# A change to a kernel

A Trainium2 kernel in raw Bass. Each change is traced through the code before it is run; then its result is given, and at the end why.

## The inputs

From the reference program:

~~~python
D_MODEL = 1024
BATCH = 1
SEQ = 512
DEPTH = 1
D_MIX = D_MODEL
D_POOL = D_MIX // 2
POOL_WINDOWS = (2, 4, 8, 16)
N_POOL_GROUPS = len(POOL_WINDOWS)
POOL_GROUP = D_POOL // N_POOL_GROUPS
D_SSM = D_MIX - D_POOL
SSM_GROUP = 16
N_SSM_GROUPS = D_SSM // SSM_GROUP
SSM_STATE = 64
N_DIR = 2
DT_MIN = 0.001
DT_MAX = 0.1
N_EXPERT_GROUPS = 4
EXPERTS_PER_GROUP = 8
TOP_K_IN_GROUP = 2
D_EXPERT = D_MODEL // 4
D_PLE = 256
RMS_EPS = 1e-6
kernel_name = 'hymba_pool_s5_hmoe_block'
F32 = jnp.float32
~~~

The reference program's inputs, by name, type and shape:

~~~text
x: float32 [1, 512, 1024]
p: float32 [1, 1, 512, 256]
g_mix: float32 [1, 1024]
w_in: float32 [1, 1024, 1024]
pool_w: float32 [1, 4, 128, 128]
pool_scale: float32 [1, 512]
ssm_a_re: float32 [1, 2, 32, 64]
ssm_a_im: float32 [1, 2, 32, 64]
ssm_log_dt: float32 [1, 2, 32]
ssm_b_re: float32 [1, 2, 32, 64, 16]
ssm_b_im: float32 [1, 2, 32, 64, 16]
ssm_c_re: float32 [1, 2, 32, 16, 64]
ssm_c_im: float32 [1, 2, 32, 16, 64]
ssm_d: float32 [1, 512]
glu_w: float32 [1, 512, 512]
glu_b: float32 [1, 512]
w_out: float32 [1, 1024, 1024]
g_ffn: float32 [1, 1024]
router_grp_w: float32 [1, 1024, 4]
router_grp_b: float32 [1, 4]
router_exp_w: float32 [1, 4, 1024, 8]
router_exp_b: float32 [1, 4, 8]
exp_w_gate: float32 [1, 4, 8, 1024, 256]
exp_w_up: float32 [1, 4, 8, 1024, 256]
exp_w_down: float32 [1, 4, 8, 256, 1024]
g_ple: float32 [1, 1024]
ple_gate_w: float32 [1, 1024, 1024]
ple_gate_b: float32 [1, 1024]
ple_proj_w: float32 [1, 256, 1024]
g_final: float32 [1024]
~~~

## The kernel

This version passes the check below. Parts that the changes do not touch are left out, as marked.

~~~python
from contextlib import ExitStack
import concourse.bass as bass
import numpy as np
from concourse import mybir
ALU = mybir.AluOpType
ACT = mybir.ActivationFunctionType
AX = mybir.AxisListType
F32 = mybir.dt.float32
I32 = mybir.dt.int32
P = 128
T = 512
DM = 1024
NT = T // P
KC = DM // P
# ... lines 15 to 29 left out
DPLE = 256
EPS = 1e-6
CAP = 64
# ... lines 33 to 36 left out
YBUF = 3
# ... lines 38 to 45 left out
def constants():
    ident = np.eye(P, dtype=np.float32)
# ... lines 48 to 50 left out
    for i, w in enumerate(WINDOWS):
# ... lines 52 to 60 left out
    half = (np.arange(P) // CAP).astype(np.float32)[:, None]
    place = np.broadcast_to((np.arange(P) % CAP).astype(np.float32), (P, P))
    return np.ascontiguousarray(np.concatenate([ident, tri, ones, edge, number, lower, pair, half, place], 1),
                                np.float32)
C_ID, C_TRI, C_ONE, C_EDGE, C_NUM, C_LOW, C_PAIR, C_HALF, C_PLACE, C_END = (
    0, 128, 256, 384, 448, 480, 488, 496, 497, 625)
def at(t, parts, off, dims):
    p0, p1 = parts
    width = t.shape[1]
    return bass.AP(t, p0 * width + off, [[width, p1 - p0]] + [list(d) for d in dims])
# ... lines 71 to 85 left out
def build(nc, A, out):
    ctx = ExitStack()
    with ctx:
# ... lines 89 to 94 left out
        ALL = (0, P)
# ... lines 96 to 98 left out
        big = sb("big", KC * DM)
        ut = sb("ut", KC * T)
        moe = sb("moe", 6144)
# ... lines 102 to 104 left out
        vec = sb("vec", 24 + 28)
# ... lines 106 to 118 left out
        bank = [ctx.enter_context(nc.psum_tensor(f"bank{k}", [P, 512], F32)) for k in range(8)]
        V_MIX, V_FFN, V_PLE, V_POOL, V_D, V_GLU, V_FB = 0, 8, 36, 24, 28, 32, 44
# ... lines 121 to 149 left out
        M_XT, M_SG, M_HT, M_Y, M_XG = 0, 2048, 2304, 2560, 4096
        Z_SSM, Z_POOL = 0, NB * T
        Q = {"oh": M_XG, "X1": M_XT + DM, "X30": M_XT + DM, "X31": M_XT + DM + NT * P}
# ... lines 153 to 179 left out
        ss_done, rms_root, rstd_done, turned_ps, ut_done = (
            sem(n) for n in ("ss_done", "rms_root", "rstd_done", "turned_ps", "ut_done"))
# ... lines 182 to 197 left out
        yd_done, zg_done, glu_ps, gate_done, cat_done, wo1_ps, h_done = (
            sem(n) for n in ("yd_done", "zg_done", "glu_ps", "gate_done", "cat_done", "wo1_ps", "h_done"))
# ... lines 200 to 214 left out
            sem(n) for n in ("comb", "ld_wple1", "gate_ps", "gate_in", "gate_sb", "gated", "fin_done"))
        stored, half_root = sem("stored"), sem("half_root")
        ident = at(cst, ALL, C_ID, [[1, P]])
        ident32 = at(cst, (0, 32), C_ID, [[1, 32]])
        B_PIN, B_TMP, B_WT = 2, 3, 4
        E_BANK = (6, 6, 6, 4)
        PS_A2, PS_T1, PS_T2 = 0, 4 * G, 6 * G
        K_BANK = (2, 1, 6, 7, 4, 5)
        Y_BANK, A_BANK, P_BANK = (0, 1, 2, 4), (5, 6, 7), (2, 4, 2, 4)
        YT_BANK, G_BANK = (3, 0, 5, 1), (2, 4, 7, 6)
        XO_CUT = (0, 12, 24, 36, 48, 58, NCH)
        ZP_ORDER, M_ORDER = (3, 2, 1, 0), (0, 2, 1, 3)
        def y_split(b):
            return (at(ring, ALL, R_Y + b // 2 * 2 * T + b % 2 * 4 * CH, [[CH, 4], [P, L], [1, CH]]),
                    at(bank[Y_BANK[b]], ALL, 0, [[P, 4], [CH, L], [1, CH]]))
        def es_rows(b, half, col, n):
            if b < 3:
                return at(moe, ALL, M_PT + half * 512 + col, [[1, n]])
            return at(zbuf, ALL, Z_POOL + half * PW_ + PAD + col, [[1, n]])
        PP_BANK = (0, 6)
        P_ROWS, P_PROJ = 19, (21, 23, 25, 27)
        H_BANK, LOG_BANK = (0, 2, 4, 2), (1, 3, 4, 2)
        ROOT3 = tuple(NT + t + 1 for t in range(NT))
        ROOT4 = tuple(2 * NT + t + 1 for t in range(NT))
        ORDER = [(0, 0), (0, 1)] + [x for e in range(NE - 1) for x in ((e + 1, 0), (e + 1, 1), (e, 2))] + [(NE - 1, 2)]
        SPOT, AFTER = list(range(NPIECE)), [None] * NPIECE
        for q in range(3 * NE):
            kept = (SPOT[q] in (10, 11) and q >= NPIECE) or (SPOT[q] in (16, 17) and q >= 52)
            if len(SPOT) < 3 * NE and not kept:
                SPOT.append(SPOT[q])
                AFTER.append(q)
        def place(e, k):
            i = SPOT[ORDER.index((e, k))]
            return ((ring, i * PIECE) if i < 12 else (big, (i - 12) * PIECE) if i < 16 else
                    (zbuf, (i - 16) * PIECE) if i < 18 else (h, (i - 18) * PIECE) if i < 20 else (ut, (i - 20) * PIECE))
        E_RN, E_SG, E_O = 2 * PIECE, 4 * PIECE, 2 * PIECE
        E_PPW, E_PIN, E_PPT = 10 * PIECE, 11 * PIECE, 11 * PIECE + NT * DPLE
        NA = NT - 1
        E_WPLE = (8 * PIECE, 0)
        O_SLOT, O_Y = 3 * PIECE, (NE - 3) % YBUF
        E_S = E_PIN
        M_GF, M_BP = 4096, 5120
# ... lines 257 to 264 left out
        def vcol(c):
            return at(vec, ALL, c, [[1, 1]])
# ... lines 267 to 283 left out
        def _(sp):
# ... lines 285 to 288 left out
            for j, done in ((0, ld_win0), (KC // 2, ld_winb)):
                sp.dma_start(at(big, ALL, j * DP, [[DP, KC // 2], [1, DP]]),
                             dr(A["w_in"], DP + j * P * DM, [[DM, P], [P * DM, KC // 2], [1, DP]])).then_inc(done, 16)
            for n, name in enumerate(("ssm_b_re", "ssm_b_im")):
# ... lines 293 to 296 left out
            for n, name in enumerate(("ssm_c_re", "ssm_c_im")):
# ... lines 298 to 301 left out
            for n, name in enumerate(("pool_scale", "ssm_d", "glu_b")):
                sp.dma_start(at(vrow, (4 * n, 4 * n + 4), 0, [[1, P]]),
                             dr(A[name], 0, [[P, 4], [1, P]])).then_inc(ld_craw, 16)
            sp.dma_start(at(vec, ALL, V_FFN, [[1, KC]]), dr(A["g_ffn"], 0, [[KC, P], [1, KC]])).then_inc(ld_craw, 16)
            sp.dma_start(at(vrow, (12, 20), 0, [[1, P]]), dr(A["g_ple"], 0, [[P, KC], [1, P]])).then_inc(ld_craw, 16)
            sp.dma_start(at(vrow, (20, 28), 0, [[1, P]]), dr(A["g_ffn"], 0, [[P, KC], [1, P]])).then_inc(ld_craw, 16)
            sp.dma_start(at(big, ALL, KC * DP, [[DP, KC], [1, DP]]),
                         dr(A["w_in"], 0, [[DM, P], [P * DM, KC], [1, DP]])).then_inc(ld_win1, 16)
            sp.wait_ge(turned_ps, KC)
# ... lines 311 to 332 left out
            for c in (2, 0):
                sp.dma_start(at(big, ALL, c * DM, [[DM, 2], [1, DM]]),
# ... lines 335 to 350 left out
            sp.dma_start(at(big, ALL, 4 * DM, [[DM, 4], [1, DM]]),
                         dr(A["w_out"], 4 * P * DM, [[DM, P], [P * DM, 4], [1, DM]])).then_inc(ld_wout1, 16)
            sp.wait_ge(y_ps, 1)
            sp.dma_start(at(ring, ALL, R_GLU, [[DP, 4], [1, DP]]),
                         dr(A["glu_w"], 0, [[DP, P], [P * DP, 4], [1, DP]])).then_inc(ld_glu, 16)
            weights(sp, 20)
            sp.wait_ge(y_ps, NB)
            for p in range(4):
                weights(sp, p)
            sp.wait_ge(yt_ps, NB)
            for p in range(4, 6):
                weights(sp, p)
            sp.wait_ge(wo0_ps, 2 * NT)
            for p in (12, 13, 17):
                weights(sp, p)
            sp.wait_ge(yd_done, NB)
            weights(sp, 16)
            sp.wait_ge(cat_done, NB)
            for p in range(6, 12):
# ... lines 370 to 376 stand in the diff
            sp.wait_ge(pick_lo, 1)
            weights(sp, 18)
            sp.wait_ge(v_stored[1], 32)
            sp.wait_ge(xT_ps, 2)
            weights(sp, 19)
            for p in range(NPIECE, 3 * NE):
                e, k = ORDER[AFTER[p]]
                if AFTER[p] == 34:
                    sp.wait_ge(gu_ps, 12)
                    sp.dma_start(at(ring, ALL, E_PIN, [[DPLE, NT], [1, DPLE]]),
                                 dr(A["p"], 0, [[DPLE, P], [P * DPLE, NT], [1, DPLE]])).then_inc(ld_ppw, 16)
                    sp.dma_start(at(ring, ALL, E_PPW, [[DM, 2], [1, DM]]),
                                 dr(A["ple_proj_w"], 0, [[DM, P], [P * DM, 2], [1, DM]])).then_inc(ld_ppw, 16)
                sp.wait_ge(gu_ps if k < 2 else dn_ps, e + 1)
                weights(sp, p)
            with sp.If(most(sp) > CAP):
                with sp.Fori(1, ROUNDS) as r:
                    with sp.Fori(0, NE) as e0:
# ... lines 395 to 403 left out
            def load_gate(half, first, n, done):
                sp.dma_start(at(ring, ALL, E_WPLE[half] + first * 512, [[512, n], [1, 512]]),
                             dr(A["ple_gate_w"], first * P * DM + half * 512, [[DM, P], [P * DM, n], [1, 512]])
                             ).then_inc(done, 16)
            def load_pairs(t):
                sp.dma_start(at(big, ALL, t * 2 * DM, [[1, 2 * DM]]),
# ... lines 410 to 445 left out
        def _(act):
# ... lines 447 to 452 left out
            def take(j, gain):
                act.activation(at(ut, ALL, j * T, [[1, T]]), bank[j][:, :], ACT.Copy, scale=vcol(gain + j)
                               ).then_inc(ut_done, 1)
# ... lines 456 to 472 left out
            for t in range(NT):
                x_squares(t)
                x_root(t)
                if t == 1:
                    act.wait_ge(c_ps, 1)
                    copy(at(vec, ALL, V_MIX, [[1, KC]]), at(bank[7], ALL, (NT - 1) * P, [[1, KC]]), early)
# ... lines 479 to 488 left out
            for j in range(KC):
                act.wait_ge(turned_ps, j + 1)
# ... lines 491 to 510 left out
            act.activation(at(vec, ALL, V_POOL, [[1, 28]]), bank[6][:, 0:28], ACT.Copy).then_inc(c_done, 1)
# ... lines 512 to 525 left out
            def es_out(b):
# ... lines 527 to 529 left out
                for half in range(2):
                    copy(es_rows(b, half, 0, 512), bank[E_BANK[b] + half][:, :], flat_sb)
            def kb_out():
# ... lines 533 to 535 left out
                copy(at(big, FWD, B_KB, kb), at(ring, FWD, R_BB, bb), kb_done)
                copy(at(big, BWD, B_KB + CH, kb), at(ring, BWD, R_BB, bb), kb_done)
                copy(at(big, ALL, B_KB + 2 * CH, kb), at(ring, ALL, R_BB, bb), kb_done)
# ... lines 539 to 614 left out
            wo0_out(5)
            xo_out(4)
            wo0_out(6)
            xo_out(5)
            for b in (0, 2):
                act.wait_ge(y_ps, b + 1)
                copy(*y_split(b), y_even)
            for i, m in enumerate(M_ORDER):
                act.wait_ge(yd_done, i + 1)
                act.activation(at(ring, ALL, R_ZG + m * T, [[1, T]]), at(ring, ALL, R_YC + m * T, [[1, T]]),
                               ACT.Gelu_apprx_tanh).then_inc(zg_done, 1)
                if i == 1:
                    wo0_out(7)
            warm(3, ACT.Sigmoid)
            for m in range(NB):
                act.wait_ge(glu_ps, m + 1)
                act.activation(at(ring, ALL, R_YC + m * T, [[1, T]]), bank[G_BANK[m]][:, :], ACT.Sigmoid,
                               bias=vcol(V_GLU + m)).then_inc(gate_done, 1)
# ... lines 633 to 639 stand in the diff
                act.wait_ge(flat_ps, NB + t + 1)
                copy(at(moe, (0, 100), M_PART + t * P, [[1, P]]), bank[H_BANK[t]][0:100, 0:P], flat_sb)
            for t in range(NA):
                act.wait_ge(h_done, 2 * (t + 1))
                mean_root(at(h, ALL, t * DM, [[1, DM]]), at(moe, ALL, M_XT, [[1, DM]]), S_SS2, t, ss_done)
                act.wait_ge(ss_done, NT + t + 1)
                act.activation(at(small, ALL, S_ROOT2 + t, [[1, 1]]), at(small, ALL, S_SS2 + t, [[1, 1]]), ACT.Sqrt,
                               bias=at(small, ALL, S_EPS, [[1, 1]]), scale=1.0 / DM).then_inc(rms_root, 1)
                scaled_rows(t)
                if t == 1:
                    part_out(0)
                    part_out(1)
            t = NA
# ... lines 653 to 659 stand in the diff
            act.activation(at(small, ALL, S_ROOT2 + t, [[1, 1]]), at(small, ALL, S_SS2 + t, [[1, 1]]), ACT.Sqrt,
                           bias=at(small, ALL, S_HALF, [[1, 1]]), scale=1.0 / DM).then_inc(rms_root, 1)
            scaled_rows(t)
            warm(5, ACT.Exp)
            act.wait_ge(d4_done, 1)
            act.activation(at(moe, ALL, Q["e4"], [[1, NT * 4]]), at(moe, ALL, Q["d4"], [[1, NT * 4]]), ACT.Exp
                           ).then_inc(ex_done, 1)
            act.wait_ge(d4_done, 2)
            act.activation(at(moe, ALL, Q["ex"], [[1, NT]]), at(moe, ALL, Q["df"], [[1, NT]]), ACT.Exp
                           ).then_inc(ex_done, 1)
            warm(6, ACT.Silu)
            def silu(e):
                act.wait_ge(gu_ps, e + 1)
                least(act, hg_sb, 2 * e)
                act.activation(at(moe, (0, CAP), M_SG, [[1, DE]]), at(bank[1 + e % 2], (0, CAP), 0, [[1, DE]]),
                               ACT.Silu).then_inc(sg_sb, 1)
            def y_out(e):
                act.wait_ge(dn_ps, e + 1)
# ... lines 678 to 692 left out
            for e in range(NE):
# ... lines 694 to 697 left out
                if e in P_PROJ:
                    for n in range(2):
                        pp_out(2 * P_PROJ.index(e) + n)
# ... lines 701 to 756 left out
        def _(dve):
            own = Chain(dve, dve_step)
            def tt(o, a, b, op):
                return dve.tensor_tensor(o, a, b, op)
# ... lines 761 to 768 left out
            def normalise(dst, base, t, col, first=0, n=KC):
                return dve.tensor_scalar(at(dst, ALL, base + t * DM + first * P, [[1, n * P]]),
                                         at(h, ALL, t * DM + first * P, [[1, n * P]]),
# ... lines 772 to 781 left out
            for first in (0, KC // 2):
                normalise(moe, M_XN, NT - 1, S_RS, first, KC // 2).then_inc(xn_done, 1)
# ... lines 784 to 892 left out
            own.do(dve.memset(at(big, FWD, B_KB + CH, kb), 0.0))
            own.settle()
            dve.memset(at(big, BWD, B_KB, kb), 0.0).then_inc(kb_done, 1)
# ... lines 896 to 911 left out
                dve.wait_ge(scan_b, n + 1)
            for n in range(NCH - 2):
                scan_step(n)
            a, b = XO_CUT[-2:]
            dve.tensor_copy(at(moe, BWD, M_XO + NCH - b, [[NCH, 2 * G], [1, b - a]]),
                            at(ring, BWD, R_X + 64 * (b - 1), [[1, 2 * G], [-64, b - a]])).then_inc(xo_bwd, 1)
            for b in (1, 3):
                dve.wait_ge(y_ps, b + 1)
                dve.tensor_copy(*y_split(b)).then_inc(y_odd, 1)
            for i, m in enumerate(M_ORDER):
                dve.wait_ge(yt_ps, i + 1)
                dve.scalar_tensor_tensor(at(ring, ALL, R_YC + m * T, [[1, T]]), at(zbuf, ALL, Z_SSM + m * T, [[1, T]]),
                                         vcol(V_D + m), bank[YT_BANK[m]][:, :], ALU.mult, ALU.add).then_inc(yd_done, 1)
            for m in range(NB):
                dve.wait_ge(gate_done, m + 1)
                tt(at(ut, ALL, (4 + m) * T, [[1, L], [L, NCH]]), at(ring, ALL, R_ZG + m * T, [[NCH, L], [1, NCH]]),
                   at(ring, ALL, R_YC + m * T, [[NCH, L], [1, NCH]]), ALU.mult).then_inc(cat_done, 1)
            def residual(n):
# ... lines 930 to 935 stand in the diff
                               ).then_inc(rstd_done, 1)
# ... lines 937 to 947 stand in the diff
                                         at(small, ALL, S_RS2 + t, [[1, 1]]), rbias[:, :], ALU.mult, ALU.add
                                         ).then_inc(logit_sb, 1)
            def qv(name, dims, off=0):
                return at(moe, ALL, Q[name] + off, dims)
            def cv(off, dims):
                return at(cst, ALL, off, dims)
            def peak(o, i, op=ALU.max):
                seq(dve.tensor_reduce(o, i, AX.X, op))
            def pick(o, a, b, c, op0, op1):
                return dve.scalar_tensor_tensor(o, a, b, c, op0, op1)
            dve.wait_ge(wo0_done, 2 * NT)
            dve.wait_ge(ld_poolw, 16 * 8)
            own.do(tt(at(moe, (0, 100), M_FOLD, [[1, 36]]), at(cst, (0, 100), C_ID, [[1, 36]]),
                      at(cst, (0, 100), C_ID + 64, [[1, 36]]), ALU.add))
            own.settle()
            for n in range(4):
                residual(n)
            norm(0)
# ... lines 966 to 1006 left out
                       ).then_inc(mask_done, 1)
                else:
                    both.then_inc(mask_done, 1)
                for k in (1, 2):
                    own.do(tt(v(f"M{k}", te), v("goh", [[4, 2], [1, 4], [0, NEG]]),
                              v(f"oh{k}", [[NEG, 2], [0, NG], [1, NEG]]), ALU.mult))
            def first_pair(t0, n):
                dve.wait_ge(rank_ps, 1 if t0 == 0 else 2)
                seq(pick(qv("rk", [[2, n], [1, 2]], 2 * t0), at(bank[5], ALL, t0 * NE, [[NE, n], [1, 2]]), 1.0,
                         qv("MS", [[NE, n], [1, 2]], t0 * NE), ALU.add, ALU.mult))
                pick(qv("X1", [[P, n], [CAP, 2], [1, CAP]], t0 * P), cv(C_PLACE, [[0, n], [CAP, 2], [1, CAP]]), 1.0,
                     qv("rk", [[2, n], [1, 2], [0, CAP]], 2 * t0), ALU.add, ALU.is_equal).then_inc(x1_done, 1)
            masks(0, lambda: residual(4))
            residual(5)
            residual(6)
            turned(2)
            norm(2)
# ... lines 1024 to 1030 stand in the diff
            logits(2)
            logits(NA)
            masks(2)
            dve.wait_ge(mask_done, 2)
            first_pair(2, 2)
            own.settle()
            tt(qv("d4", [[4, NT], [1, 4]]), at(logit, ALL, 0, [[36, NT], [1, 4]]), qv("gm", [[1, NT], [0, 4]]), ALU.subtract
               ).then_inc(d4_done, 1)
            one, four, eight = [[1, NT]], [[4, NT], [1, 4]], [[NEG, NT], [1, NEG]]
            tt(qv("df", one), qv("m2", one), qv("m1", one), ALU.subtract).then_inc(d4_done, 1)
            own.do(dve.tensor_scalar(qv("pm", [[1, 2 * NT]]), cv(C_PAIR, [[1, 2 * NT]]), float(EMPTY), None,
                                     ALU.subtract))
            te = [[NE, NT], [1, NE]]
            for k in (1, 2):
                own.do(tt(qv("pa", te, (k - 1) * NT * NE), qv(f"M{k}", te), at(bank[5], ALL, 0, te), ALU.mult))
            own.settle()
            for k in (1, 2):
                own.do(tt(qv("rh", [[NE, NT], [1, NE]], (k - 1) * NT * NE), qv(f"M{k}", [[NE, NT], [1, NE]]),
# ... lines 1049 to 1051 left out
            def x_out(k, signal, rows=0, gain=V_FFN):
                for n in range(2):
                    if rows:
                        dve.wait_ge(xT_ps, rows - 1 + n)
                    tt(at(moe, ALL, M_XT + k * DM + n * 512, [[P, 4], [1, P]]), at(bank[n * 6], ALL, 0, [[P, 4], [1, P]]),
                       at(vec, ALL, gain + 4 * n, [[1, 4], [0, P]]), ALU.mult).then_inc(signal, 1)
            x_out(0, xT_sb, 2, V_FB)
# ... lines 1059 to 1069 left out
            for n, parts in enumerate(((0, CAP), (CAP, P))):
# ... lines 1071 to 1095 left out
            def weights_and_slots():
# ... lines 1097 to 1103 left out
                for k, col in enumerate((S_W1, S_W2)):
                    own.do(tt(at(small, ALL, S_V + k * NT, one), at(small, ALL, col, one), at(small, ALL, S_RS2, one),
                              ALU.mult))
                for i, x in enumerate((NE - 2, NE - 1)):
# ... lines 1108 to 1143 left out
                        dve.tensor_copy(at(moe, ALL, M_HT, [[1, P]]), bank[3][:, 0:P]).then_inc(hT_sb, 1)
            with dve.Else():
                pass
            def combine(t):
                dve.wait_ge(ld_pairs[t], 32)
                for n in range(2):
                    hv = at(h, ALL, t * DM + n * 512, [[1, 512]])
                    for k, col in enumerate((S_V, S_V + NT)):
                        dve.scalar_tensor_tensor(hv, at(big, ALL, t * 2 * DM + k * DM + n * 512, [[1, 512]]),
                                                 at(small, ALL, col + t, [[1, 1]]), hv, ALU.mult, ALU.add
                                                 ).then_inc(comb, 1)
                        if k == 0:
                            dve.wait_ge(comb, 6 * t + 2 * n + 1)
                for n in range(2):
                    hv = at(h, ALL, t * DM + n * 512, [[1, 512]])
                    dve.wait_ge(cmb_ps, 2 * t + n + 1)
                    dve.wait_ge(comb, 6 * t + 4)
                    dve.scalar_tensor_tensor(hv, hv, at(small, ALL, S_ROOT2 + t, [[1, 1]]), bank[2 * t + n][:, :],
# ... lines 1162 to 1168 stand in the diff
                dve.wait_ge(gate_ps, n + 1)
                dve.scalar_tensor_tensor(at(ring, ALL, E_SG + n * 512, [[1, 512]]), bank[n][:, :],
                                         at(small, ALL, S_RS3 + n // 2, [[1, 1]]), at(moe, ALL, M_BP + n % 2 * 512, [[1, 512]]),
                                         ALU.mult, ALU.add).then_inc(gate_in, 1)
            def gated_sum(n):
                sg, hv = at(ring, ALL, E_SG + n * 512, [[1, 512]]), at(h, ALL, n * 512, [[1, 512]])
                dve.wait_ge(gate_sb, n + 1)
                seq(tt(sg, sg, at(zbuf, ALL, n * 512, [[1, 512]]), ALU.mult))
                tt(hv, hv, sg, ALU.add).then_inc(gated, 1)
            def scaled(t, col, width):
                return dve.scalar_tensor_tensor(at(ring, ALL, E_O + t * DM + col, [[1, width]]),
                                                at(h, ALL, t * DM + col, [[1, width]]), at(small, ALL, S_RS4 + t, [[1, 1]]),
                                                at(moe, ALL, M_GF + col, [[1, width]]), ALU.mult, ALU.mult)
            def final(t):
                if t == 0:
                    dve.wait_ge(ld_fin, 16)
                inverse(S_RS4 + t, 1, NT + ROOT4[t])
                scaled(t, 0, DM).then_inc(fin_done, 1)
# ... lines 1187 to 1215 left out
        def _(pool):
# ... lines 1217 to 1258 left out
            for step, i in enumerate(ZP_ORDER):
# ... lines 1260 to 1279 left out
            for n in range(2 * NT):
                pool.wait_ge(wo0_sb, n + 1)
                hv = at(h, ALL, n * 512, [[1, 512]])
                pool.tensor_tensor(hv, hv, at(moe, ALL, M_PT + (n % 2) * 512, [[1, 512]]), ALU.add
# ... lines 1284 to 1290 left out
            own.do(pool.memset(at(moe, ALL, M_XG + DM, [[1, DM]]), 0.0))
# ... lines 1292 to 1297 left out
            def rows_in(k, index, done):
                pool.indirect_dma_start(at(moe, ALL, M_XG + k * DM, [[1, DM]]), None, v_d,
                                        bass.IndirectOffsetOnAxis(ap=index, axis=0),
                                        bounds_check=T - 1, oob_is_err=False).then_inc(done, 16)
            def rows_out(k, index, done):
                pool.indirect_dma_start(pairs, bass.IndirectOffsetOnAxis(ap=index, axis=0),
# ... lines 1304 to 1315 left out
            seq(pool.memset(at(moe, ALL, M_XG, [[1, DM]]), 0.0))
# ... lines 1317 to 1360 left out
            for n in range(2 * (NT - 1)):
                sg, hv = at(ring, ALL, E_SG + n * 512, [[1, 512]]), at(h, ALL, n * 512, [[1, 512]])
                pool.wait_ge(gate_sb, n + 1)
                seq(pool.tensor_tensor(sg, sg, at(zbuf, ALL, n * 512, [[1, 512]]), ALU.mult))
                pool.tensor_tensor(hv, hv, sg, ALU.add).then_inc(gated, 1)
        @block.tensor
        def _(pe):
            def mm(o, a, b, start, stop, loose=False):
                return pe.matmul(o, a, b, start=start, stop=stop, skip_group_check=loose)
            def rv(off, n, parts=ALL):
                return at(ring, parts, off, [[1, n]])
            def win(m, dst, col, between=None):
                order = (1, 3, 5, 7, 0, 2, 4, 6)
                for j in order:
                    if between and j == order[4]:
                        between()
                    last = mm(bank[dst][:, :], at(big, ALL, col + j * DP + m * P, [[1, P]]),
                              at(ut, ALL, j * T, [[1, T]]), j == order[0], j == order[-1])
# ... lines 1379 to 1382 left out
            for t in range(NT):
                pe.wait_ge(xn_done, t + 1)
                for j in range(KC):
# ... lines 1386 to 1389 left out
                    last = pe.transpose(bank[j][:, t * P:(t + 1) * P], at(moe, ALL, M_XN + t * DM + j * P, [[1, P]]),
                                        ident)
                    if t == NT - 1:
                        last.then_inc(turned_ps, 1)
            def lam_turned():
                pe.wait_ge(lam_done, 1)
                pe.wait_ge(ut_done, KC)
                for k, src in enumerate((12, 13, 14, 15)):
# ... lines 1398 to 1400 left out
            for j in range(KC):
                pe.wait_ge(ut_done, j + 1)
# ... lines 1403 to 1406 left out
                last = mm(bank[0][:, :], at(big, ALL, j * DP, [[1, P]]), at(ut, ALL, j * T, [[1, T]]),
# ... lines 1408 to 1410 left out
            for ri in range(2):
                for m in range(NB):
                    pe.transpose(bank[4 + ri][:, m * P:(m + 1) * P], rv(R_CRAW + ri * 512 + m * P, P), ident)
# ... lines 1414 to 1427 left out
            def states_rows(b):
# ... lines 1429 to 1433 left out
                for q in range(GB // 2):
                    for hh in range(2):
                        g = 2 * q + hh
                        last = mm(bank[E_BANK[b] + q // 2][hh * NCH:(hh + 1) * NCH, q % 2 * 2 * P:(q % 2 + 1) * 2 * P],
# ... lines 1438 to 1440 left out
            def states_turned(b):
                pe.wait_ge(flat_sb, 2 * (b + 1))
                for ri in range(2):
                    for q in range(GB // 2):
                        last = pe.transpose(bank[E_BANK[b] + ri][:, q * P:(q + 1) * P],
                                            es_rows(b, q // 2, (q % 2 * 2 + ri) * P, P), ident)
                last.then_inc(e_ps, 1)
            def w_rows(b, hb):
                pe.wait_ge(w_built, 2 * b + hb + 1)
                least(pe, wt_done, 2 * (2 * b + hb))
                for ri in range(2):
                    for g in range(4 * hb, 4 * hb + 4):
                        last = pe.transpose(bank[B_WT + ri][:, (g % 4) * P:(g % 4 + 1) * P],
                                            rv(R_W + ri * 1024 + g * P, P), ident)
# ... lines 1455 to 1482 left out
            for pos in range(16):
                dst, col = bank[K_BANK[pos // 3]], pos % 3 * 9 * CH
                for hh in range(2):
                    g = hh * 16 + pos
                    for k, c_off in enumerate((R_CW, R_CWN)):
                        last = mm(dst[hh * NS:(hh + 1) * NS, col:col + 9 * CH],
                                  at(big, ALL, B_KB + (k * G + g) * KB, [[1, NS]]),
# ... lines 1490 to 1492 left out
            def pool_out(i):
# ... lines 1494 to 1496 left out
                mm(bank[P_BANK[i]][:, :], at(moe, ALL, M_PW + m * P, [[1, P]]),
                   at(zbuf, ALL, Z_POOL + m * PW_ + PAD, [[1, T]]), True, True).then_inc(a_ps, 1)
            def cat_rows(c, t):
                if c < 4:
                    return at(zbuf, ALL, Z_POOL + c * PW_ + PAD + t * P, [[1, P]])
                return at(ut, ALL, c * T + t * P, [[1, P]])
            def wout(n, dst, chunks):
                t, half = n // 2, n % 2
                for c in chunks:
                    if n == 0 and c >= 4:
                        pe.wait_ge(cat_done, c - 3)
                    last = mm(bank[dst][:, :], cat_rows(c, t),
                              at(big, ALL, c * DM + half * 512, [[1, 512]]), c == chunks[0], c == chunks[-1])
# ... lines 1510 to 1513 left out
            def wout0_part(n, chunks):
                t, half = n // 2, n % 2
                for c in chunks:
                    got = mm(bank[A_BANK[n]][:, :], cat_rows(c, t),
                             at(big, ALL, c * DM + half * 512, [[1, 512]]), c == 3, c == 0, True)
                return got
# ... lines 1520 to 1544 left out
            for b in range(NB):
                for k in range(4):
                    for hh in range(2):
                        g = 16 * hh + 4 * b + k
                        mm(chunk_rows(b, hh)[:, k * P:(k + 1) * P], rv(R_U + g * NCH, NCH), rv(R_T + g * P, P),
                                  k == 0, False, True)
            def y_rows(b):
                for k in range(4):
                    for ri, c_off in enumerate((R_CW, R_CWN)):
                        for hh in range(2):
                            g = 16 * hh + 4 * b + k
                            last = mm(chunk_rows(b, hh)[:, k * P:(k + 1) * P],
# ... lines 1557 to 1559 left out
            def y_turned(m):
                hh, half = m // 2, m % 2
                pe.wait_ge(y_even, half + 1)
                pe.wait_ge(y_odd, half + 1)
                parts = (hh * NS, (hh + 1) * NS)
                for s in range(L):
                    last = pe.transpose(bank[YT_BANK[m]][:, s * NCH:(s + 1) * NCH],
                                        at(ring, parts, R_Y + half * 2 * T + s * P, [[1, P]]),
                                        at(cst, parts, C_ID + hh * NS, [[1, NS]]))
                last.then_inc(yt_ps, 1)
            pe.wait_ge(xo_fwd, len(XO_CUT) - 1)
            pe.wait_ge(xo_bwd, len(XO_CUT) - 1)
            for b in range(NB):
                y_rows(b)
            pe.wait_ge(wo0_sb, 7)
            y_turned(0)
            y_turned(2)
            wout0(7)
            y_turned(1)
            y_turned(3)
            pe.wait_ge(ld_glu, 16)
            pe.wait_ge(wo0_sb, 8)
            for m in range(NB):
                for i, c in enumerate(M_ORDER):
                    if m == 0:
                        pe.wait_ge(zg_done, i + 1)
                    last = mm(bank[G_BANK[m]][:, :], rv(R_GLU + c * DP + m * P, P), rv(R_ZG + c * T, T),
                              i == 0, i == NB - 1)
# ... lines 1588 to 1604 stand in the diff
                    for hh in range(2):
                        jj = j + hh * KC // 2
                        got = mm(bank[H_BANK[t]][hh * 64:hh * 64 + 36, 0:P], at(rw, ALL, jj * 36, [[1, 36]]),
                                 at(moe, ALL, M_XG + t % 2 * DM + jj * P, [[1, P]]), j == 0, j == KC // 2 - 1, True)
                got.then_inc(flat_ps, 1)
            def fold(t):
                pe.wait_ge(flat_sb, 2 * NB + t + 1)
                mm(bank[LOG_BANK[t]][:, 0:36], at(moe, (0, 100), M_PART + t * P, [[1, P]]),
# ... lines 1613 to 1620 stand in the diff
            def rank(part):
                pe.wait_ge(mask_done, part + 1)
                total = bank[5][:, NT * NE:(NT + 1) * NE]
                if part == 0:
                    mm(bank[5][:, 0:2 * NE], at(cst, ALL, C_TRI, [[1, P]]), at(moe, ALL, Q["MS"], [[1, 2 * NE]]),
                       True, False, True)
                    mm(bank[5][:, 0:3 * NE], at(cst, ALL, C_ONE, [[1, P]]), at(moe, ALL, Q["px"], [[1, 3 * NE]]),
                       False, False, True)
                    got = mm(bank[5][:, 3 * NE:5 * NE], at(cst, ALL, C_ONE, [[1, P]]),
                             at(moe, ALL, Q["px"] + 2 * NE, [[0, 2], [1, NE]]), False, False, True)
                else:
                    mm(bank[5][:, 2 * NE:4 * NE], at(cst, ALL, C_TRI, [[1, P]]),
                       at(moe, ALL, Q["MS"] + 2 * NE, [[1, 2 * NE]]), False, False, True)
                    mm(bank[5][:, 3 * NE:5 * NE], at(cst, ALL, C_ONE, [[1, P]]),
                       at(moe, ALL, Q["MS"] + 2 * NE, [[0, 2], [1, NE]]), False, False, True)
                    got = mm(total, at(cst, ALL, C_ONE, [[1, P]]), at(moe, ALL, Q["MS"] + 3 * NE, [[1, NE]]),
                             False, True, True)
                got.then_inc(rank_ps, 1)
            def picked(t):
                pe.wait_ge(x1_done, 1 if t < 2 else 2)
                pe.wait_ge(v_done, t + 1)
                for j in range(KC):
                    got = mm(bank[j // 4 * 6][:, (j % 4) * P:(j % 4 + 1) * P], at(h, ALL, t * DM + j * P, [[1, P]]),
                             at(moe, ALL, Q["X1"] + t * P, [[1, P]]), t == 0 and j % 4 == 0, t == NA, True)
                    if t == NA and j % 4 == 3:
                        got.then_inc(xT_ps, 1)
                if t == 1:
                    got.then_inc(pick_lo, 1)
            def wout1(n):
                wout(n, n, range(4, 8)).then_inc(wo1_ps, 1)
            def wout1_part(n, chunks):
                t, half = n // 2, n % 2
                for c in chunks:
# ... lines 1654 to 1659 stand in the diff
            wout1_part(6, (4, 5))
            part(0)
            turned(1)
            wout1_part(7, (4, 5))
            part(1)
            wout1_part(4, (4,))
            fold(0)
            fold(1)
            wout1_part(4, (5, 6, 7)).then_inc(wo1_ps, 1)
# ... lines 1669 to 1675 stand in the diff
            logits(NA)
            picked(0)
            picked(1)
            rank(1)
            picked(2)
            picked(NA)
            def table():
                pe.wait_ge(place_done, 1)
                for n in range(2 * NT):
                    got = mm(bank[6][:, 0:NE], at(moe, ALL, Q["oh"] + n * P, [[1, P]]),
                             at(moe, ALL, Q["rh"] + n * NE, [[1, NE]]), n == 0, n == 2 * NT - 1)
                got.then_inc(tbl_ps, 1)
            def p_rows():
                pe.wait_ge(ld_ppw, 32)
                pe.wait_ge(xT_sb, P_ROWS + 3)
                for k in range(NT):
                    for j in range(2):
                        rows = pe.transpose(bank[PP_BANK[j]][:, k * P:(k + 1) * P], rv(E_PIN + k * DPLE + j * P, P), ident)
                rows.then_inc(ppt_ps, 1)
            def proj(e, n):
                t, half = n // 2, n % 2
                pe.wait_ge(ppt_sb, 4)
                pe.wait_ge(xT_sb, e + 3)
                for j in range(2):
                    got = mm(bank[PP_BANK[n % 2]][:, :], rv(E_PPT + j * T + t * P, P),
                             rv(E_PPW + j * DM + half * 512, 512), j == 0, j == 1)
                got.then_inc(pp_ps, 1)
            def slots(x):
                pe.wait_ge(x1_done, 4 if x == NE - 1 else 3)
                for t in range(NT):
                    got = pe.transpose(bank[7 if x == NE - 1 else 1][:, t * P:(t + 1) * P], at(moe, ALL, Q[f"X{x}"] + t * P, [[1, P]]), ident)
                got.then_inc(ppt_ps, 1)
            def combined(t):
                for n in range(2):
                    parts = (n * CAP, (n + 1) * CAP)
                    for x in (NE - 2, NE - 1):
                        turned = (at(ring, parts, E_S + t * P, [[1, P]]) if x == NE - 1 else
                                  at(small, parts, S_S30 + t * P, [[1, P]]) if t < 2 else at(rw, parts, (t - 2) * P, [[1, P]]))
                        got = mm(bank[2 * t + n][:, :], turned, at(moe, parts, M_Y + x % YBUF * 512, [[1, 512]]),
                                 x == NE - 2, x == NE - 1, True)
                    got.then_inc(cmb_ps, 1)
            def x_rows(k):
                for j in range(KC):
                    last = pe.transpose(bank[j // 4 * 6][:, (j % 4) * P:(j % 4 + 1) * P],
                                        at(moe, ALL, M_XG + k * DM + j, [[KC, P]]), ident)
                    if j % 4 == 3:
                        last.then_inc(xT_ps, 1)
            def gate_up(k, odd, gate_w, up_w, dst, rows=0, between=None):
                for j in range(KC):
                    if rows and j % 4 == 0:
                        pe.wait_ge(xT_sb, rows - 1 + j // 4)
                    if between and j == 4:
                        between()
                    for n, w in enumerate((gate_w, up_w)):
                        last = mm(bank[dst][n * CAP:(n + 1) * CAP, 0:DE],
# ... lines 1731 to 1733 left out
            def h_rows():
                return pe.transpose(bank[3][:, 0:P], vrow[:, :], ident)
            def down(k, w, dst):
                for j in range(2):
                    for n in range(2):
                        last = mm(bank[dst][n * CAP:(n + 1) * CAP, :], at(moe, ALL, M_HT + k * P + j * CAP, [[1, CAP]]),
# ... lines 1740 to 1768 left out
            for e in range(1, NE):
                if e > 1:
                    h_step(e)
                if e % 2 == 0 and e + 2 < NE:
                    if e == P_ROWS + 1:
                        pe.wait_ge(ppt_sb, 4)
                    if e - 1 in P_PROJ:
                        pe.wait_ge(pp_done, 2 * P_PROJ.index(e - 1) + 2)
# ... lines 1777 to 1781 left out
                if e in P_PROJ:
                    for n in range(2):
                        proj(e, 2 * P_PROJ.index(e) + n)
# ... lines 1785 to 1794 left out
                        dma48 = pe.snap(turn * 48)
                        pe.wait_ge(o_xg, dma16)
                        x_rows(0)
                        pe.wait_ge(xT_sb, x_count)
                        pe.wait_ge(o_w, dma48)
                        gate_up(0, 0, (ring, O_SLOT), (ring, O_SLOT + PIECE), 1).then_inc(gu_ps, 1)
                        pe.wait_ge(hg_sb, h_count)
                        h_rows().then_inc(hT_ps, 1)
                        pe.wait_ge(hT_sb, count)
                        down(0, (ring, O_SLOT + 2 * PIECE), 4).then_inc(dn_ps, 1)
                pe.wait_ge(dn_sb, NE * ROUNDS)
            with pe.Else():
                pass
            pe.wait_ge(ppt_sb, 5)
            pe.wait_ge(dn_sb, NE)
            for t in range(NT):
                combined(t)
            def gate(n):
# ... lines 1813 to 1819 stand in the diff
            def turned_h(t):
                for n in range(2):
                    pe.wait_ge(comb, 6 * t + n + 5)
                    for j in range(4 * n, 4 * n + 4):
                        last = pe.transpose(bank[2 * t + n][:, (j % 4) * P:(j % 4 + 1) * P],
                                            at(h, ALL, t * DM + j * P, [[1, P]]), ident)
                    last.then_inc(turned_ps, 1)
            turned_h(0)
            pe.wait_ge(ld_wple, 32)
            for t in range(NT):
                gate(2 * t)
                if t + 1 < NT:
                    turned_h(t + 1)
                pe.wait_ge(ld_wple1, 16)
                gate(2 * t + 1)
_INS = ["x", "p", "g_mix", "w_in", "pool_w", "pool_scale", "ssm_a_re", "ssm_a_im", "ssm_log_dt", "ssm_b_re",
        "ssm_b_im", "ssm_c_re", "ssm_c_im", "ssm_d", "glu_w", "glu_b", "w_out", "g_ffn", "router_grp_w",
        "router_grp_b", "router_exp_w", "router_exp_b", "exp_w_gate", "exp_w_up", "exp_w_down", "g_ple",
# ... lines 1838 to 1853 left out
~~~

## The check

Each version is built for the chip and then run in the instruction-level simulator with its race detector on. The run must end, and the outputs must be finite and agree with the reference within bounds. A version can fail by a data race, a semaphore race, a deadlock, NaN or inf, wrong values, a read of memory that it has not written, or a refusal by the build. The simulator fills memory that was never written with NaN and refuses most reads of bytes that still belong to an earlier tile.

## Change 1, to the kernel above

~~~diff
--- before.py
+++ after.py
@@ -370,7 +370,7 @@
                 weights(sp, p)
             sp.wait_ge(wo1_ps, 6)
             weights(sp, 14)
-            sp.wait_ge(wo1_ps, 2 * NT)
+            sp.wait_ge(wo1_ps, 2 * NT + 1)
             for p in (15, 21):
                 weights(sp, p)
             sp.wait_ge(v_stored[0], 32)
@@ -633,7 +633,7 @@
             warm(4, ACT.Sqrt)
             def scaled_rows(t):
                 act.wait_ge(rstd_done, NT + t + 1)
-                act.wait_ge(turned_ps, KC + t + 1 + (t == NA))
+                act.wait_ge(turned_ps, KC + t + 1 + 2 * (t == NA))
                 hv = at(h, ALL, t * DM, [[1, DM]])
                 act.activation(hv, hv, ACT.Copy, scale=at(small, ALL, S_RS2 + t, [[1, 1]])).then_inc(v_done, 1)
             def part_out(t):
@@ -653,7 +653,7 @@
             act.wait_ge(h_done, 2 * NT - 1)
             mean_root(at(h, ALL, t * DM, [[1, 512]]), at(moe, ALL, M_XT, [[1, 512]]), S_HALF, 0, half_in)
             part_out(2)
-            act.wait_ge(h_done, 2 * NT)
+            act.wait_ge(h_done, 2 * NT + 1)
             mean_root(at(h, ALL, t * DM + 512, [[1, 512]]), at(moe, ALL, M_XT + 512, [[1, 512]]), S_SS2, t, ss_done)
             act.wait_ge(ss_done, 2 * NT)
             act.wait_ge(half_root, 1)
@@ -930,6 +930,10 @@
                 dve.wait_ge(wo1_ps, n + 1)
                 hv = at(h, ALL, n * 512, [[1, 512]])
                 tt(hv, bank[n][:, :], hv, ALU.add).then_inc(h_done, 1)
+            def residual_end(q):
+                dve.wait_ge(wo1_ps, 2 * NT + q)
+                hv = at(h, ALL, (2 * NT - 1) * 512 + q * 256, [[1, 256]])
+                tt(hv, bank[7][:, q * 256:(q + 1) * 256], hv, ALU.add).then_inc(h_done, 1)
             def norm(t):
                 dve.wait_ge(rms_root, NT + 1 + t)
                 dve.reciprocal(at(small, ALL, S_RS2 + t, [[1, 1]]), at(small, ALL, S_ROOT2 + t, [[1, 1]])
@@ -937,11 +941,11 @@
                 dve.wait_ge(rstd_done, NT + 1 + t)
             def turned(t):
                 least(dve, flat_ps, NB + t - 1 if t > 1 else 0)
-                for n in range(2):
-                    dve.wait_ge(turned_ps, KC + 1 + (t if t < NA else NA + n))
-                    tt(at(moe, ALL, M_XG + t % 2 * DM + n * 512, [[P, 4], [1, P]]),
-                       at(bank[H_BANK[t] + n], ALL, 0, [[P, 4], [1, P]]),
-                       at(vec, ALL, V_FB + 4 * n, [[1, 4], [0, P]]), ALU.mult).then_inc(ut_done, 1)
+                for k, (first, n) in enumerate(((0, 4), (4, 4)) if t < NA else ((0, 4), (4, 2), (6, 2))):
+                    dve.wait_ge(turned_ps, KC + 1 + (t if t < NA else NA + k))
+                    tt(at(moe, ALL, M_XG + t % 2 * DM + first * P, [[P, n], [1, P]]),
+                       at(bank[H_BANK[t] + first // 4], ALL, first % 4 * P, [[P, n], [1, P]]),
+                       at(vec, ALL, V_FB + first, [[1, n], [0, P]]), ALU.mult).then_inc(ut_done, 1)
             def logits(t):
                 dve.wait_ge(log_ps, t + 1)
                 dve.scalar_tensor_tensor(at(logit, ALL, t * 36, [[1, 36]]), bank[LOG_BANK[t]][:, 0:36],
@@ -1024,7 +1028,8 @@
             dve.wait_ge(half_in, 1)
             dve.tensor_scalar(at(small, ALL, S_HALF, [[1, 1]]), at(small, ALL, S_HALF, [[1, 1]]), 1.0 / DM, EPS, ALU.mult,
                               ALU.add).then_inc(half_root, 1)
-            residual(7)
+            residual_end(0)
+            residual_end(1)
             turned(NA)
             first_pair(0, 2)
             norm(NA)
@@ -1162,7 +1167,7 @@
                                              ALU.mult, ALU.add).then_inc(comb, 1)
             def turned_g_ple(t):
                 for n in range(2):
-                    dve.wait_ge(turned_ps, KC + 1 + NT + 2 * t + n + 1)
+                    dve.wait_ge(turned_ps, KC + 2 + NT + 2 * t + n + 1)
                     tt(at(ut, ALL, 4 * n * T + t * P, [[T, 4], [1, P]]), at(bank[2 * t + n], ALL, 0, [[P, 4], [1, P]]),
                        at(vec, ALL, V_PLE + 4 * n, [[1, 4], [0, P]]), ALU.mult).then_inc(ut_done, 1)
             def gate(n):
@@ -1588,17 +1593,17 @@
                 last.then_inc(glu_ps, 1)
             pe.wait_ge(ld_wout1, 16)
             def turned(t):
-                for n in range(2):
-                    pe.wait_ge(h_done, 2 * (t + 1) if t < NA else 2 * t + n + 1)
-                    for j in range(4 * n, 4 * n + 4):
-                        rows = pe.transpose(bank[H_BANK[t] + n][:, (j % 4) * P:(j % 4 + 1) * P],
-                                            at(h, ALL, t * DM + j * P, [[1, P]]), ident)
-                    if t == NA:
+                for j in range(KC):
+                    if t < NA and j == 0:
+                        pe.wait_ge(h_done, 2 * (t + 1))
+                    if t == NA and j in (0, 4, 6):
+                        pe.wait_ge(h_done, 2 * t + 1 + (0, 4, 6).index(j))
+                    rows = pe.transpose(bank[H_BANK[t] + j // 4][:, (j % 4) * P:(j % 4 + 1) * P],
+                                        at(h, ALL, t * DM + j * P, [[1, P]]), ident)
+                    if j == KC - 1 or (t == NA and j in (3, 5)):
                         rows.then_inc(turned_ps, 1)
-                        if n == 0:
-                            rank(0)
-                if t < NA:
-                    rows.then_inc(turned_ps, 1)
+                    if t == NA and j == 3:
+                        rank(0)
             def part(t):
                 pe.wait_ge(ut_done, KC + 2 * (t + 1))
                 for j in range(KC // 2):
@@ -1613,8 +1618,8 @@
                    at(moe, (0, 100), M_FOLD, [[1, 36]]), True, True).then_inc(log_ps, 1)
             def logits(t):
                 for j in range(KC):
-                    if j % 4 == 0:
-                        pe.wait_ge(ut_done, KC + 2 * (t + 1) if t < NA or j else KC + 2 * t + 1)
+                    if j in (0, 4, 6):
+                        pe.wait_ge(ut_done, KC + 2 * t + 1 + (0, 4, 6).index(j))
                     got = mm(bank[LOG_BANK[t]][:, 0:36], at(moe, ALL, M_XG + t % 2 * DM + j * P, [[1, P]]),
                              at(rw, ALL, j * 36, [[1, 36]]), j == 0, j == KC - 1)
                 got.then_inc(log_ps, 1)
@@ -1654,6 +1659,13 @@
                     got = mm(bank[n][:, :], at(ut, ALL, c * T + t * P, [[1, P]]),
                              at(big, ALL, c * DM + half * 512, [[1, 512]]), c == 4, c == 7, True)
                 return got
+            def wout1_end(n):
+                t, half = n // 2, n % 2
+                for q in range(2):
+                    for c in (6, 7):
+                        got = mm(bank[n][:, q * 256:(q + 1) * 256], at(ut, ALL, c * T + t * P, [[1, P]]),
+                                 at(big, ALL, c * DM + half * 512 + q * 256, [[1, 256]]), False, c == 7, True)
+                    got.then_inc(wo1_ps, 1)
             for n in range(4):
                 wout1(n)
             turned(0)
@@ -1669,7 +1681,7 @@
             wout1(5)
             wout1_part(6, (6, 7)).then_inc(wo1_ps, 1)
             turned(2)
-            wout1_part(7, (6, 7)).then_inc(wo1_ps, 1)
+            wout1_end(7)
             part(2)
             turned(NA)
             fold(2)
@@ -1813,7 +1825,7 @@
                 t, half = n // 2, n % 2
                 for j in range(KC):
                     if j % 4 == 0:
-                        pe.wait_ge(ut_done, KC + 2 * NT + 2 * t + 1 + j // 4)
+                        pe.wait_ge(ut_done, KC + 1 + 2 * NT + 2 * t + 1 + j // 4)
                     last = mm(bank[n][:, :], at(ut, ALL, j * T + t * P, [[1, P]]), rv(E_WPLE[half] + j * 512, 512),
                               j == 0, j == KC - 1)
                 last.then_inc(gate_ps, 1)
~~~

### Trace

1. The hunks, in order.
 - SP: the wait before pieces 15 and 21 rises from `wo1_ps` 8 to 9 (`2 * NT + 1`).
 - ACT `scaled_rows`: the wait for t=3 goes from `turned_ps` KC+5=13 to KC+6=14.
 - ACT second half: `h_done` 8 becomes 9.
 - DVE: new `residual_end(q)`, on bank 7 columns q*256 and h columns 3584+q*256.
 - DVE `turned(3)`: three pieces (4, 2, 2 blocks) instead of two.
 - DVE: `residual(7)` becomes two `residual_end` calls.
 - DVE `turned_g_ple`: base plus 1.
 - PE `turned`: three signals for t=3. PE `logits`: waits at j=0, 4, 6.
 - PE `wout1_end(7)`: two column halves, each signalling `wo1_ps`.
 - PE `gate`: `ut_done` base plus 1.

2. `wo1_ps` counts. Increments on PE in order: wout1(0..3) give 4, the end of 4 gives 5, wout1(5) gives 6, part 6 gives 7, wout1_end q=0 gives 8, q=1 gives 9. `residual(n)` waits n+1, so residual(6) waits 7. `residual_end(0)` waits 2*4+0=8 and `residual_end(1)` waits 9. SP's 6 is unchanged; its last wait of 9 means every read of w_out in `big` is done. These agree. `wo1_ps` has only PE as producer in the printed lines.

3. Accumulation in bank 7. `wout1_part(7, (4, 5))` opens with start at c==4 over the full 512 columns, and c=5 adds, stop False. Then for q=0, c=6 and c=7 go to columns 0–255 with start False; for q=1 to columns 256–511. Does anything start another group in bank 7 in between? H_BANK is (0,2,4,2), LOG_BANK (1,3,4,2), and `turned` uses H_BANK and H_BANK+1: banks 0/1, 2/3, 4/5, 2/3. `rank` uses 5. None touches 7, so the bits stay set and each half adds. The w_out slice `c * DM + half * 512 + q * 256` matches the output columns. Stop is given per half at c==7, and `skip_group_check` is True (`loose`).

4. Is there a PSUM bank collision on bank 7? After q=0 signals 8, DVE's `residual_end(0)` may read `bank[7][:, 0:256]` across all 128 partitions, while PE immediately runs q=1's two matmuls writing `bank[7][:, 256:512]`, also all 128 partitions. PE's q=1 loop has no wait on `h_done` or on anything else. The Trainium skill's PSUM page says that a TensorE write and a VectorE read in one bank × quadrant collide even at disjoint columns. The question is whether anything else holds DVE or PE back.
 - On DVE, before `residual_end(0)`: turned(2), norm(2) (which needs `rms_root` 7 from ACT), then some unprinted lines, then `dve.wait_ge(half_in, 1)` and the half tensor_scalar. `half_in` comes from ACT's `mean_root` on h columns 0–511 of t=3, which needs `h_done` 7. That is residual(6), after wo1_ps 7.
 - DVE's turned(2) waits turned_ps KC+3, signalled by PE's `turned(2)`, just before `wout1_end(7)`. So DVE then does two tensor_tensor pieces, norm(2), and the half step before reaching `residual_end(0)`.
 - PE in the meantime runs four matmuls: fp32, two with 256 columns, and again two. DVE would typically be later in time than q=1's end, but none of these lines is an ordering. The only wait tying `residual_end(0)` to PE is `wo1_ps` 8, before q=1.
 Thus q=1's writes to bank 7 and the read by `residual_end(0)` are unordered by any printed semaphore.

5. Does another wait imply that q=1 finished before DVE's read? For this, DVE must have learned of the increment of q=1's last matmul (`wo1_ps` 9) or of some later PE increment, such as those of `part(2)` (flat_ps), `turned(3)` (turned_ps 12 and up), or `fold(2)` (log_ps 3). DVE's `logits(2)` is after `residual_end`. `least(dve, flat_ps, NB + t - 1 ...)` for t=2 needs NB+1, from part(0), which precedes. ACT's `part_out(2)` waits flat_ps NB+3, given by part(2), which follows `wout1_end`; but ACT does that after `mean_root(... half_in)`, so `half_in` does not carry it. ACT's scaled_rows(2) waits turned_ps KC+3, before q=1. No printed chain closes it.

6. Does the check count a same-bank, disjoint-column pair as a race? Elsewhere the kernel offers a comparison: bank 5 takes rank(0) in columns 0–39 and rank(1) later, while DVE's `first_pair(0, 2)` reads bank 5 columns 0–31 after `rank_ps` 1. `rank(1)` waits `mask_done` 2, given by masks(2), which on DVE's queue is after `first_pair(0, 2)`; those two are ordered. `turned(3)` puts n=0 in bank 2 and n=1 in bank 3, split by bank in the old version: the old waits per half read bank 2 while bank 3 was written. In `picked`, `xT_ps` is likewise per bank. The printed earlier code splits by bank, so it gives no evidence that sharing is tolerated.

7. A second place of the same kind is `turned(3)`. PE signals after j=3 (bank 2), j=5 and j=7 (both bank 3). DVE's k=1 piece waits turned_ps 8+1+3+1=13 and reads bank 3 columns 0–255 while PE transposes j=6 and 7 into bank 3 columns 256–511. Is PE held at j=6? It waits `h_done` 2*3+1+2=9, from `residual_end(1)`. On DVE both `residual_end` calls precede `turned(NA)`, so `h_done` 9 can be met well before the k=1 read. PE then runs j=6, 7 directly after j=5, which signals 13. DVE, waiting at k=1 for 13, wakes as PE writes j=6 and 7 of bank 3. Here the overlap is close in time: DVE's k=0 piece may delay it, but no wait orders them. This is a second unordered PE write and DVE read in one bank.

8. The remaining counts. `turned_ps`: 8 + three = 11, then 12, 13, 14; ACT's 14 before overwriting h is right. `turned_g_ple`: 8+2+4+0+1=15, the first increment after 14; right. `ut_done`: 8, then 2 each for t=0..2 gives 14, then 15, 16, 17; logits(3) waits 15, 16, 17 at j=0, 4, 6. logits(2) waits 13, 14, 15 if j=6 is taken literally: KC+4+1+2=15. That is one piece beyond turned(2)'s 14, so it would need DVE's `turned(NA)` k=0.

9. Is logits(2) on PE called? The printed calls include fold(0), fold(1), part(2), turned(NA), fold(2), logits(NA); only t=3 uses `logits`. The over-count is harmless. Part(2) waits 8+6=14, satisfied. `gate` waits 8+1+8+1=18 at first, the first increment after 17. No cycle: turned(3) j=0 waits h_done 7, j=4 waits 8, j=6 waits 9, all from DVE lines preceding `turned(NA)`, and rank(0) needs masks(0), earlier on DVE.

10. Weighing. Counts and arithmetic agree, and no deadlock appears. What remains are two unordered pairs in one bank and quadrants: `residual_end(0)` reading bank 7 against q=1's matmuls, met first in program order, and `turned(NA)` k=1 reading bank 3 against transposes j=6, 7. Disjoint columns do not save either, since the bank is the unit. The forecast is a PSUM bank conflict, reported as a data race; the doubt is whether the detector sees bytes only.

Verdict before the run: it fails with a data race (chance of passing: 22 in 100).

### Result

The version failed with a data race.

~~~text
PsumBankConflict: PSUM bank conflict (core 0): DVE READ(bank7) and the earlier PE WRITE(bank7) both use PSUM bank 7, partitions 0-31, and nothing orders them: the earlier instruction is PE instruction #558 and engine DVE is only synchronized with PE instructions through #556.
Prior Instruction I-3547 :  PE Matmult out=[dt.float32@bank7_set+256:[[512, 128], [1, 256]]] in=[dt.float32@big_set+7936:[[8192, 128], [1, 256]], dt.float32@ut_set+3968:[[4096, 128], [1, 128]]] start_tensor_calc=False stop_tensor_calc=True tile_size=(128, 128) tile_position=(0, 0)  update:S[wo1_ps]++1
Current Instruction I-1771 : DVE TensorTensor wait:S[wo1_ps]>=8 out=[dt.float32@h_set+3584:[[4096, 128], [1, 256]]] in=[dt.float32@bank7_set:[[512, 128], [1, 256]], dt.float32@h_set+3584:[[4096, 128], [1, 256]]] op=AluOpType.add  update:S[h_done]++1
~~~

## Trying a fix

Steps 4 and 5 found it: I-3547 is the q=1, c=7 matmul of `wout1_end`, I-1771 is `residual_end(0)`, released at `wo1_ps` 8. Step 7's bank 3 pair is the same slip. A repair needs separate banks; another wait would serialise the halves.

~~~diff
--- before.py
+++ after.py
@@ -934,5 +934,5 @@
                 dve.wait_ge(wo1_ps, 2 * NT + q)
                 hv = at(h, ALL, (2 * NT - 1) * 512 + q * 256, [[1, 256]])
-                tt(hv, bank[7][:, q * 256:(q + 1) * 256], hv, ALU.add).then_inc(h_done, 1)
+                tt(hv, bank[(7, 0)[q]][:, q * 256:(q + 1) * 256], hv, ALU.add).then_inc(h_done, 1)
             def norm(t):
                 dve.wait_ge(rms_root, NT + 1 + t)
@@ -945,5 +945,5 @@
                     dve.wait_ge(turned_ps, KC + 1 + (t if t < NA else NA + k))
                     tt(at(moe, ALL, M_XG + t % 2 * DM + first * P, [[P, n], [1, P]]),
-                       at(bank[H_BANK[t] + first // 4], ALL, first % 4 * P, [[P, n], [1, P]]),
+                       at(bank[7 if first == 6 else H_BANK[t] + first // 4], ALL, first % 4 * P, [[P, n], [1, P]]),
                        at(vec, ALL, V_FB + first, [[1, n], [0, P]]), ALU.mult).then_inc(ut_done, 1)
             def logits(t):
@@ -1599,5 +1599,6 @@
                     if t == NA and j in (0, 4, 6):
                         pe.wait_ge(h_done, 2 * t + 1 + (0, 4, 6).index(j))
-                    rows = pe.transpose(bank[H_BANK[t] + j // 4][:, (j % 4) * P:(j % 4 + 1) * P],
+                    dst = 7 if t == NA and j >= 6 else H_BANK[t] + j // 4
+                    rows = pe.transpose(bank[dst][:, (j % 4) * P:(j % 4 + 1) * P],
                                         at(h, ALL, t * DM + j * P, [[1, P]]), ident)
                     if j == KC - 1 or (t == NA and j in (3, 5)):
@@ -1660,11 +1661,9 @@
                              at(big, ALL, c * DM + half * 512, [[1, 512]]), c == 4, c == 7, True)
                 return got
-            def wout1_end(n):
-                t, half = n // 2, n % 2
-                for q in range(2):
-                    for c in (6, 7):
-                        got = mm(bank[n][:, q * 256:(q + 1) * 256], at(ut, ALL, c * T + t * P, [[1, P]]),
-                                 at(big, ALL, c * DM + half * 512 + q * 256, [[1, 256]]), False, c == 7, True)
-                    got.then_inc(wo1_ps, 1)
+            def wout1_end(q, chunks):
+                for c in chunks:
+                    got = mm(bank[(7, 0)[q]][:, q * 256:(q + 1) * 256], at(ut, ALL, c * T + NA * P, [[1, P]]),
+                             at(big, ALL, c * DM + 512 + q * 256, [[1, 256]]), c == 4, c == 7, True)
+                return got
             for n in range(4):
                 wout1(n)
@@ -1673,14 +1672,16 @@
             part(0)
             turned(1)
-            wout1_part(7, (4, 5))
+            wout1_end(0, (4, 5))
             part(1)
             wout1_part(4, (4,))
             fold(0)
             fold(1)
+            wout1_end(1, (4, 5))
             wout1_part(4, (5, 6, 7)).then_inc(wo1_ps, 1)
             wout1(5)
             wout1_part(6, (6, 7)).then_inc(wo1_ps, 1)
             turned(2)
-            wout1_end(7)
+            for q in range(2):
+                wout1_end(q, (6, 7)).then_inc(wo1_ps, 1)
             part(2)
             turned(NA)
~~~

The second half accumulates in bank 0, free once `fold(0)` has waited for `part_out(0)`; its chunks 4 and 5 precede `wo1_ps` 6, so piece 14 stays safe. Blocks 6 and 7 go to bank 7, free at `h_done` 8. `picked` writes bank 0 only after `x1_done`, past both reads. Counts stay the same. The remaining risk is a left-out wait on `ut_done`, `turned_ps` or `h_done` that still uses an old count. Chance of passing: 84 in 100.

The patched version passed the check.

The run confirms the patched version in the simulator; it was not run on a chip. The patch cures the fault: each half has its own bank and no wait is added, so the PE and DVE overlap stays. It gives up the earlier place of the second half's chunks 4 and 5, now after `fold(1)`. Separate banks are not the only repair: a wait for `wo1_ps` 9 before `residual_end(0)` would also remove the reported race, but it would give up the overlap. The move of blocks 6 and 7 to bank 7 was not tested alone; the need for it rests on the printed waits that step 7 follows, not on a run.

## Why change 1 failed

Disjoint columns do not separate the two accesses, because the deciding rule counts bank and partitions. The message states it, and the Trainium skill's PSUM page agrees. `wo1_ps` 8 releases `residual_end(0)` to read bank 7 before the q=1 matmuls, and no wait orders their writes to that bank with the read. In the kernel before the change, `residual(7)` waited for `wo1_ps` 8, which came after every matmul of that group in bank 7. On a chip an overlap in time would raise `PSUM_COLLISION` and can give wrong data (not run).

The trace in hindsight. Steps 4 and 5 decided it and hold on that point. Step 6 is false in its numbers. "rank(0) in columns 0–39" should be 0–159, since `5*NE` with NE = 4 × 8 = 32 is 160; "reads bank 5 columns 0–31" should be 0, 1, 32 and 33. Step 4 is false where it puts "some unprinted lines" between `norm(2)` and `dve.wait_ge(half_in, 1)`: the lines after `norm(2)`, 1024 to 1030, stand in the diff and begin with that wait. None of these errors affects the finding. The result settles the doubt in step 10 whether the detector "sees bytes only": it goes by bank. Step 7's second conflict, in bank 3, was not reached by the failing run; the patched version does not have it, because blocks 6 and 7 go to bank 7 on both PE and DVE.

To carry over. When a matmul result is split into column pieces that are signalled separately, check that the next piece does not write the PSUM bank and quadrant that another engine is already released to read; disjoint columns do not order the two.
